# A change to a kernel

A Trainium2 kernel in raw Bass. Each change is traced through the code before it is run; then its result is given, and at the end why.

## The inputs

From the reference program:

~~~python
D_MODEL = 1024
BATCH = 1
SEQ = 512
DEPTH = 2
GRID_W = 64
Q_BLOCK = 128
N_BRANCHES = 4
BRANCH_WIDTH = 256
A_Q_HEADS = 4
A_KV_HEADS = 2
A_HEAD_DIM = 64
ROPE_THETA = 10000.0
SSM_HEADS = 4
SSM_HEAD_DIM = 64
SSM_GROUPS = 2
SSM_STATE = 128
SSM_CONV = 5
SSM_CHUNK = 128
DIFF_HEADS = 4
DIFF_QK_DIM = 32
DIFF_V_DIM = 64
REL_BUCKETS = 32
REL_MAX_DIST = 128
SGU_GROUPS = 4
SGU_GROUP_DIM = 64
SGU_CHUNK = 128
N_EXPERTS = 16
EC_CAPACITY = 2
D_FF_EXPERT = 1024
PLE_DIM = 256
EPS = 1e-6
IN_SIZES = (
    A_Q_HEADS * A_HEAD_DIM, A_KV_HEADS * A_HEAD_DIM, A_KV_HEADS * A_HEAD_DIM,
    SSM_HEADS * SSM_HEAD_DIM, SSM_HEADS * SSM_HEAD_DIM,
    SSM_GROUPS * SSM_STATE, SSM_GROUPS * SSM_STATE, SSM_HEADS, SSM_HEADS,
    DIFF_HEADS * 2 * DIFF_QK_DIM, DIFF_HEADS * 2 * DIFF_QK_DIM, DIFF_HEADS * DIFF_V_DIM,
    2 * SGU_GROUPS * SGU_GROUP_DIM,
)
IN_WIDTH = sum(IN_SIZES)
CONV_CH = SSM_HEADS * SSM_HEAD_DIM + 2 * SSM_GROUPS * SSM_STATE
HEAD_DIM = 64
BLOCK = 128
def setup_inputs(seed=0):
    out = dict(first_inputs(seed))
    for name, value in second_inputs(seed + 1).items():
        if name != "x":
            out[name + "_2"] = value
    return out
def setup_inputs(seed=0):
    import zlib
    import numpy as np
    out = dict(_drawn_inputs(seed))
    spreads = {}
    factors = {'g_qnorm': 8.0,
     'g_knorm': 8.0,
     'd_skip': 3.976,
     'g_sgu': 2.807,
     'b_spatial': 2.767,
     'g_ple': 4.825,
     'norm_g_2': 8.0,
     'b_ada_2': 6.608,
     'sinks_2': 64.0,
     'w_br_a_2': 2.898,
     'w_br_b_2': 2.775}
    for name, (base, spread) in spreads.items():
        noise = np.random.default_rng([zlib.crc32(name.encode()), seed]).standard_normal(out[name].shape)
        drawn = base * np.exp(spread * noise) if base else spread * noise
        out[name] = __import__('jax').numpy.asarray(drawn.astype(out[name].dtype))
    for name, factor in factors.items():
        out[name] = (out[name] * factor).astype(out[name].dtype)
    return out
~~~

## The kernel

This version passes the check below. Parts that the changes do not touch are left out, as marked.

~~~python
from contextlib import ExitStack
import math
import numpy as np
import concourse.bass as bass
from concourse import mybir
F32 = mybir.dt.float32
F32R = mybir.dt.float32r
ACT = mybir.ActivationFunctionType
ALU = mybir.AluOpType
AX_X = mybir.AxisListType.X
P = 128
S = 512
NT = S // P
D = 1024
# ... lines 15 to 20 left out
Z_Z, Z_XBC, Z_DT = 512, 768, 1536
# ... lines 22 to 42 left out
class Signals:
    def __init__(self, nc, ctx):
        self.banks = [{n: ctx.enter_context(nc.semaphore(f"{n}_{b}")) for n in SIGNALS} for b in range(2)]
# ... lines 46 to 60 left out
def mixer_kernel(nc, a, out):
    with ExitStack() as ctx:
# ... lines 63 to 66 left out
        X = sb("residual", [P, NT, D])
# ... lines 68 to 88 left out
        R = sb("branches", [P, 7680])
        work_at = (nc.sbuf_base + 31) // 32 * 32
        T = sb("work", [P, 6144])
# ... lines 92 to 95 left out
        small = sb("small", [P, 640])
# ... lines 97 to 112 left out
        skew = nc.dram_tensor("skew_scratch", (4, P * 1025), F32, kind="Internal").ap()
        bias_rows = nc.dram_tensor("bias_scratch", (4, 1024), F32, kind="Internal").ap()
# ... lines 115 to 119 left out
        def load_constants():
            s = signals.stage()
            onehot, rel = T[0:32, 0:1024], small[0:32, 0:4]
            rows = T[0:4, 2048:3072].rearrange("p (b n) -> p b n", b=2)
            with nc.Block() as block:
                @block.sync
                def _(e):
# ... lines 127 to 131 left out
                    e.dma_start(bias_rows.rearrange("h (b n) -> h b n", b=2), rows).then_inc(s["stored"], 16)
                    e.wait_ge(s["stored"], 16)
                    e.wait_ge(s["landed_0"], 32)
                @block.tensor
                def _(e):
# ... lines 137 to 140 left out
                def _(e):
                    for c in range(2):
                        e.wait_ge(s["stage_c"], c + 1)
                        e.activation(rows[:, c, :], PS[0:4, c, :], ACT.Copy).then_inc(s["stage_b"], 1)
# ... lines 145 to 166 left out
        def scaled_hi(e, s, n, scale_col):
            for j in range(n):
                e.wait_ge(s["turned"], j + 1)
                e.activation(T_hi[:, j, :], PS[:, j % 4, :], ACT.Copy, scale=scale_col[:, j:j + 1]).then_inc(s["turned_taken_scalar"], 1)
# ... lines 171 to 188 left out
        def norm_stage(loads, scale_col, bias_col=None, experts_of=None, save=False, slabs=None, ple=None):
# ... lines 190 to 192 left out
            with nc.Block() as block:
                @block.sync
                def _(e):
# ... lines 196 to 200 left out
                    if save:
                        e.dma_start(x_saved.rearrange("(t p) d -> p t d", p=P), X[:, :, :]).then_inc(s["stored"], 16)
# ... lines 203 to 210 left out
                    if save:
                        e.wait_ge(s["stored"], 16)
                @block.scalar
                def _(e):
# ... lines 215 to 224 left out
                    for t in range(2, NT):
                        e.activation(U[:, t, :], X[:, t, :], ACT.Copy, scale=rstd[:, t:t + 1]).then_inc(s["scaled_by_scalar"], 1)
# ... lines 227 to 239 left out
                def _(e):
# ... lines 241 to 247 left out
                    e.tensor_scalar(var, ssq, 1.0 / D, EPS, ALU.mult, ALU.add).then_inc(s["var_ready"], 1)
# ... lines 249 to 264 left out
                def _(e):
# ... lines 266 to 293 left out
        x_pad = R[:, 0:6 * 516].rearrange("p (c n) -> p c n", c=6)
        xc = R[:, 4096:7168].rearrange("p (c n) -> p c n", c=6)
        dt_land = R[:, 7168:7232]
# ... lines 297 to 299 left out
        def front_stage(l):
            s = signals.stage()
            Z = z_view(IN1)
            decay = X[:, :, :].rearrange("p t d -> p (t d)").rearrange("p (d t h n) -> p d t h n", d=2, t=NT, h=4)
            xw = R[:, 0:2048].rearrange("p (d t n) -> p d t n", d=2, t=NT)
            prev = R[:, 2048:4096].rearrange("p (d t n) -> p d t n", d=2, t=NT)
            th = T[:, 0:1024].rearrange("p (b n) -> p b n", b=2)
            Y = T[:, 0:1024].rearrange("p (t n) -> p t n", t=NT)
            spread = T[:, 1024:3072].rearrange("p (b h n) -> p b h n", b=4, h=4)
            zs = T[:, 1024:2048].rearrange("p (t n) -> p t n", t=NT)
            off = T[:, 2048:3072].rearrange("p (b n) -> p b n", b=4)
# ... lines 311 to 317 stand in the diff
            dt_row, dtb, alog, ea = small[:, 40:56], small[:, 40:48], small[:, 48:56], small[:, 56:64]
            dtx = small[:, 64:96].rearrange("p (t c) -> p t c", t=NT)
            sp = small[:, 96:128].rearrange("p (t c) -> p t c", t=NT)
            dta = small[:, 160:192].rearrange("p (t c) -> p t c", t=NT)
            delta = small[:, 512:544].rearrange("p (t c) -> p t c", t=NT)
            acs = small[:, 544:576].rearrange("p (d t h) -> p d t h", d=2, t=NT)
            r_last = small[:, 576:608].rearrange("p (d t h) -> p d t h", d=2, t=NT)
# ... lines 325 to 335 stand in the diff
            def by_channel(q):
                return q < 3 or q >= 9
            def first_step(q):
                return 2 * q if q < 3 else 6 + 4 * (q - 3) if q < 9 else 30 + 2 * (q - 9)
# ... lines 340 to 346 left out
                return ap.rearrange("p (h n) -> p h n", h=4)
            def spread_h(ap):
                return ap.unsqueeze(2).to_broadcast([P, 4, 64])
            with nc.Block() as block:
# ... lines 351 to 386 stand in the diff
                    e.dma_start(gate_saved[l, :].rearrange("(p j) -> p j", p=P), ada[:, 16:24]).then_inc(s["stored"], 16)
                    load_late(1)
                    e.wait_ge(s["side_landed"], 64)
                    e.wait_ge(s["stored"], 48)
                @block.tensor
                def _(e):
                    def channels(q, h):
# ... lines 394 to 399 left out
                        for k in range(KD):
                            for m, (w, x) in enumerate(((hi, T_hi), (lo, T_hi), (hi, T_lo))):
                                ins = e.matmul(PS[:, o % 4, :], w[:, k, :], x[:, k, :], start=k == 0 and m == 0, stop=k == KD - 1 and m == 2)
                        ins.then_inc(s["dense_ready"], 1)
                    def tokens(q, t):
# ... lines 405 to 410 left out
                        for k in range(4):
                            for m, (x, w) in enumerate(((T_hi, hi), (T_hi, lo), (T_lo, hi))):
                                ins = e.matmul(PS[:, o % 4, :], x[:, 4 * kh + k, t * P:(t + 1) * P], w[:, k, :], start=kh == 0 and k == 0 and m == 0, stop=kh == 1 and k == 3 and m == 2)
                        ins.then_inc(s["dense_ready"], 1)
                    def steps_of_dt():
                        e.wait_ge(s["lo_ready"], 1)
                        for k in range(KD):
                            for m, (w, x) in enumerate(((dt_hi, T_hi), (dt_lo, T_hi), (dt_hi, T_lo))):
                                ins = e.matmul(PS[0:8, 7, :], w[:, k, :], x[:, k, :], start=k == 0 and m == 0, stop=k == KD - 1 and m == 2)
                        ins.then_inc(s["side_ready"], 1)
                    def turn_dt():
                        e.wait_ge(dt_taken, 1)
                        for t in range(NT):
                            ins = e.transpose(PS[:, 6, t * 8:(t + 1) * 8], dt_T[:, t * P:(t + 1) * P], ident[0:8, 0:8])
# ... lines 425 to 461 left out
                    def outputs(t):
# ... lines 463 to 527 left out
                def _(e):
# ... lines 529 to 535 left out
                    def evict(o):
                        e.wait_ge(s["dense_ready"], step_of_tile(o) + 1)
                        src = PS[:, o % 4, :]
                        t = (o - 6) % 4
                        if o < 6:
                            e.activation(x_pad[:, o, 2:514], src, ACT.Copy).then_inc(s["dense_scalar"], 1)
                        elif o < 10:
                            e.activation(Z[:, t, Z_Z:Z_Z + 256], src[:, 0:256], ACT.Copy, scale=0.5)
                            e.activation(Z[:, t, C_V:C_V + 256], src[:, 256:512], ACT.Copy).then_inc(s["dense_scalar"], 1)
                        elif o < 14:
                            e.activation(Z[:, t, A_QK:A_QK + 512], src, ACT.Copy).then_inc(s["dense_scalar"], 1)
                        elif o < 18:
                            e.activation(Z[:, t, D_UV:D_UV + 512], src, ACT.Copy).then_inc(s["dense_scalar"], 1)
                        else:
                            e.activation(Z[:, o - 18, C_Q:C_Q + 512], src, ACT.Copy).then_inc(s["dense_scalar"], 1)
# ... lines 551 to 555 left out
                    def tanh(c):
# ... lines 557 to 559 left out
                        e.activation(th[:, c % 2, :], xc[:, c, :], ACT.Tanh).then_inc(s["tanh_done"], 1)
# ... lines 561 to 564 left out
                        e.wait_ge(s["gate_done"], t + 1)
                        if t:
                            e.wait_ge(s["squares_ready"], t)
                        e.activation(junk, Y[:, t, :], ACT.Square, accum_out=ssq[:, t:t + 1]).then_inc(s["squares_ready"], 1)
# ... lines 569 to 574 stand in the diff
                    e.activation(dt_T, PS[0:8, 7, :], ACT.Copy).then_inc(dt_taken, 1)
                    evict(0)
                    e.wait_ge(s["stage_a"], 1)
                    e.activation(sp, dtx, ACT.Abs).then_inc(s["scalar_step"], st.add("scalar_step"))
                    e.wait_ge(s[st.name], st.value)
                    e.activation(sp, sp, ACT.Exp, scale=-1.0).then_inc(s["scalar_step"], st.add("scalar_step"))
                    e.wait_ge(s[st.name], st.value)
                    e.activation(sp, sp, ACT.Ln, bias=1.0).then_inc(s["stage_b"], 1)
                    evict(1)
                    evict(2)
# ... lines 585 to 587 left out
                    evict(3)
                    for i in range(4):
                        decay_exp(i)
                    evict(4)
# ... lines 592 to 594 left out
                    evict(5)
# ... lines 596 to 598 left out
                    e.activation(to_end, to_end, ACT.Exp).then_inc(s["exp_done"], 1)
                    e.activation(r_last, r_last, ACT.Exp).then_inc(s["exp_done"], 1)
                    e.activation(acs, acs, ACT.Exp).then_inc(s["exp_done"], 1)
# ... lines 602 to 604 left out
                    evict(6)
                    for t in range(NT):
                        take_tokens(t)
                    evict(7)
                    evict(8)
                    to_hi(6)
                    evict(9)
                    e.wait_ge(s["dense_scalar"], 10)
                    e.activation(zs, Z[:, :, Z_Z:Z_Z + 256], ACT.Tanh).then_inc(s["gate_ready"], 1)
                    to_hi(7)
                    evict(10)
                    evict(11)
                    to_hi(8)
                    evict(12)
                    square(0)
                    evict(13)
                    square(1)
                    to_hi(9)
                    square(2)
                    square(3)
# ... lines 625 to 636 stand in the diff
                    e.memset(x_pad[:, :, 514:516], 0.0).then_inc(s["pool_ready"], 1)
                    for i, (d, t) in enumerate(pairs):
                        v = decay[:, d, t, :, :]
                        e.wait_ge(s["stage_h"], i + 1)
                        e.tensor_tensor(v, v, delta[:, t, 4 * d:4 * d + 4].unsqueeze(2).to_broadcast([P, 4, P]), ALU.mult).then_inc(s["stage_done"], 1)
                        if d:
                            both = decay[:, 0, t, :, :]
                            e.wait_ge(s["stage_done"], i + 1)
                            e.tensor_tensor(both, both, v, ALU.add).then_inc(s["pool_ready"], 1)
                    e.wait_ge(s["xc_ready"], 6)
                    for t in range(NT):
                        e.wait_ge(s["turned_taken_scalar"], t + 1)
                        e.tensor_tensor(h4(Y[:, t, :]), h4(tok[:, t, 0:256]), spread_h(dskip), ALU.mult).then_inc(s["pool_ready"], 1)
                @block.vector
                def _(e):
                    st = Tally()
                    def inner(ins):
                        ins.then_inc(s["vector_step"], st.add("vector_step"))
                    def after_inner():
                        e.wait_ge(s["vector_step"], st.counts["vector_step"])
# ... lines 657 to 665 left out
                    def take_rows(i):
                        d, t = pairs[i]
                        rows = PS[:, 4 + (i + 1) % 4, :].rearrange("p (h n) -> p h n", h=4)
                        last = 0 if d else P - 1
                        e.wait_ge(s["stage_g"], i + 1)
                        inner(e.tensor_copy(r_last[:, d, t, :], rows[:, :, last]))
                        for h in range(4):
                            ins = e.scalar_tensor_tensor(decay[:, d, t, h, :], rows[:, h, :], acs[:, d, t, h:h + 1], neg_ge if d else neg_le, ALU.subtract, ALU.add)
# ... lines 674 to 679 stand in the diff
                            inner(e.tensor_scalar(xc[:, c, :], x_pad[:, c, 0:512], cw[:, c, 0:1], cw[:, c, 5:6], ALU.mult, ALU.add))
                        for k in range(1, 5):
                            for c in (c0, c0 + 1):
# ... lines 683 to 697 left out
                    def use_gram(t):
                        e.wait_ge(s["gram_ready"], t + 1)
                        e.wait_ge(s["pool_ready"], 3 + t)
# ... lines 701 to 706 left out
                    def carry():
                        e.wait_ge(s["product_ready"], 4)
                        for d, order in ((0, (0, 1, 2, 3)), (1, (3, 2, 1, 0))):
                            inner(e.tensor_copy(prev[:, d, order[1], :], PS[:, state_bank[order[0]], d * 256:(d + 1) * 256]))
                            for n in (1, 2):
                                now, nxt = order[n], order[n + 1]
                                after_inner()
                                inner(e.tensor_tensor(h4(tmp), h4(prev[:, d, now, :]), spread_h(r_last[:, d, now, :]), ALU.mult))
                                after_inner()
                                inner(e.tensor_tensor(prev[:, d, nxt, :], tmp, PS[:, state_bank[now], d * 256:(d + 1) * 256], ALU.add))
                            after_inner()
                        e.sem_inc(s["product_taken"], 1)
                    def take_output(t):
# ... lines 720 to 723 left out
                        e.wait_ge(s["pool_ready"], 7 + t)
# ... lines 725 to 728 left out
                        after_inner()
                        e.wait_ge(s["output_taken"], t + 1)
                        for d in parts:
                            inner(e.tensor_tensor(y, y, off[:, 2 * (t % 2) + d, :], ALU.add))
                            after_inner()
                        e.tensor_tensor(y, y, zs[:, t, :], ALU.mult).then_inc(s["gate_done"], 1)
                    e.wait_ge(s["hi_ready"], 1)
                    e.tensor_tensor(dt_lo[:, :, :], dt_land.rearrange("p (k n) -> p k n", k=KD), dt_hi[:, :, :].bitcast(F32), ALU.subtract).then_inc(s["lo_ready"], 1)
                    to_lo(1)
# ... lines 738 to 743 stand in the diff
                    inner(e.scalar_tensor_tensor(delta, dtx, 0.0, sp, ALU.max, ALU.add))
                    after_inner()
                    e.scalar_tensor_tensor(dta, delta, -1.0, ea.unsqueeze(1).to_broadcast([P, NT, 8]), ALU.mult, ALU.mult).then_inc(s["stage_c"], 1)
# ... lines 747 to 749 left out
                    e.wait_ge(s["pool_ready"], 2)
# ... lines 751 to 754 left out
                    after_inner()
# ... lines 756 to 772 left out
                    after_inner()
# ... lines 774 to 778 left out
                    e.wait_ge(s["exp_done"], 3)
                    for d in range(2):
                        inner(e.tensor_tensor(to_end[:, d, :, :], to_end[:, d, :, :], delta[:, :, 4 * d:4 * d + 4], ALU.mult))
                    after_inner()
# ... lines 783 to 786 left out
                    use_gram(1)
                    to_lo(6)
                    use_gram(2)
                    use_gram(3)
# ... lines 791 to 796 stand in the diff
                    for t in range(1, NT):
                        take_output(t)
                    e.wait_ge(s["squares_ready"], NT)
                    e.tensor_scalar(var, ssq, 1.0 / 256, EPS, ALU.mult, ALU.add).then_inc(s["var_ready"], 1)
                    to_lo(9)
                    e.wait_ge(s["root_ready"], 1)
                    inner(e.reciprocal(rstd, root))
# ... lines 804 to 820 stand in the diff
        def embedding_stage(l):
            s = signals.stage()
            sg = T[:, 0:2048].rearrange("p (b n) -> p b n", b=4)
            tmp = T[:, 2048:4096].rearrange("p (b n) -> p b n", b=4)
            with nc.Block() as block:
                @block.sync
                def _(e):
                    signals.zero_other(e)
                    for kh in range(2):
# ... lines 830 to 832 left out
                        if not kh:
                            e.dma_start(ple_side[:, :, :], ple_side_w(l, 1)).then_inc(s["side_landed"], 16)
                @block.tensor
                def _(e):
                    for q in range(2):
                        for kh in range(2):
                            if q or kh:
                                e.wait_ge(s["lo_ready"], 2 * q + kh)
                            for t in range(NT):
                                if q and kh == 0:
                                    e.wait_ge(s["exp_done"], t + 1)
                                exact_products(e, PS[:, t, :], t, kh, kh, 512).then_inc(s["product_ready"], 1)
                            if q and kh == 0:
                                e.wait_ge(s["side_landed"], 16)
# ... lines 847 to 852 left out
                def _(e):
                    def sigmoids(q):
                        for t in range(NT):
# ... lines 856 to 858 left out
                            e.activation(sg[:, t, :], PS[:, t, :], ACT.Sigmoid).then_inc(s["exp_done"], 1)
# ... lines 860 to 869 left out
                def _(e):
# ... lines 871 to 874 left out
                    def add(q):
                        for t in range(NT):
                            d = X[:, t, q * 512:(q + 1) * 512]
                            e.wait_ge(s["exp_done"], NT * q + t + 1)
# ... lines 879 to 909 left out
        def route_stage(l):
# ... lines 911 to 918 left out
            with nc.Block() as block:
                @block.sync
                def _(e):
# ... lines 922 to 926 left out
                def _(e):
# ... lines 928 to 945 left out
                def _(e):
# ... lines 947 to 949 left out
                    e.activation(aff, aff, ACT.Exp).then_inc(s["exp_done"], 1)
# ... lines 951 to 953 left out
                def _(e):
                    e.memset(ones_row, 1.0).then_inc(s["pool_ready"], 1)
                @block.vector
                def _(e):
# ... lines 958 to 966 left out
                    e.wait_ge(s["exp_done"], 1)
# ... lines 968 to 982 left out
                    e.wait_ge(s["pool_ready"], 1)
# ... lines 984 to 993 left out
        def expert_stage(l, gain_col):
# ... lines 995 to 1000 left out
            with nc.Block() as block:
                @block.sync
                def _(e):
# ... lines 1004 to 1018 left out
                def _(e):
# ... lines 1020 to 1026 left out
                    def pair(i2, par, last):
# ... lines 1028 to 1053 left out
                        e.wait_ge(s["pool_ready"], i + 1)
# ... lines 1055 to 1070 left out
                    e.sem_inc(s["stage_h"], 8)
# ... lines 1072 to 1078 left out
                def _(e):
                    with e.Fori(0, n_pairs) as i:
# ... lines 1081 to 1087 left out
                        e.wait_ge(s["pool_ready"], i + 1)
                        e.activation(result_hi[:, :, :], PS[:, 4:6, :], ACT.Copy, scale=slot_weight).then_inc(s["output_taken"], 1)
                @block.vector
                def _(e):
# ... lines 1092 to 1096 left out
                    def pair(i, last):
# ... lines 1098 to 1100 left out
                        ins.then_inc(s["pool_ready"], 1)
# ... lines 1102 to 1126 left out
        def layer2_stage(l):
            s = signals.stage()
            Xf = X[:, :, :].rearrange("p t d -> p (t d)")
# ... lines 1130 to 1148 left out
            side_landed = [s["side_landed_0"], s["side_landed_1"]]
# ... lines 1150 to 1334 left out
            with nc.Block() as block:
                @block.sync
                def _(e):
                    signals.zero_other(e)
                    for q in range(slabs):
                        if q == 3:
                            e.dma_start(sink_row, a["sinks_2"][l, :].partition_broadcast(P)).then_inc(s["inputs_loaded"], 16)
# ... lines 1342 to 1345 left out
                        if 0 <= lag < 12:
                            for g in (2 * lag, 2 * lag + 1):
                                if g >= 2:
                                    e.wait_ge(s["side_ready"], g - 1)
                                e.dma_start(side[:, g % 2, :, :], a["w_sides_2"][l, g, :, :, :]).then_inc(side_landed[g % 2], 16)
                        if q == slabs - 4:
                            e.wait_ge(s["output_taken"], 8)
                            e.dma_start(X[:, :, :], x_saved.rearrange("(t p) d -> p t d", p=P)).then_inc(s["x_loaded"], 16)
                            e.dma_start(row_out, gate_saved[l, :].partition_broadcast(P)).then_inc(s["x_loaded"], 16)
                @block.tensor
                def _(e):
# ... lines 1357 to 1361 left out
                    def dense(i):
# ... lines 1363 to 1404 left out
                        if kind == "gate":
                            g, n = st["g"], st["n"]
                            e.wait_ge(side_landed[g % 2], 16 * (g // 2 + 1))
# ... lines 1408 to 1416 left out
                    def logits(h):
# ... lines 1418 to 1422 left out
                        for kb in (0, 1, 3, 2):
# ... lines 1424 to 1426 left out
                            first = cols(kb, kb).start
# ... lines 1428 to 1447 left out
                    def attend(j):
                        def turn_probs(x):
                            for hh in range(2):
                                u = unit(x, hh)
                                e.wait_ge(s["probs_ready"], u + 1)
# ... lines 1453 to 1501 left out
                def _(e):
# ... lines 1503 to 1510 left out
                    def merged_to_hi(c):
                        e.wait_ge(s["gate_done"], KD + c + 1)
                        e.activation(merged2_hi[:, c, :], merged2[:, c, :], ACT.Copy, scale=0.5).then_inc(s["merged_hi"], 1)
# ... lines 1514 to 1517 left out
                    def evict(i):
                        if i < 0 or i in evicted:
                            return
                        evicted.add(i)
                        st = steps[i]
                        kind, b = st["kind"], i % 2
                        if kind not in ("silu", "gate") and st["by"] != "S":
                            return
                        e.wait_ge(s["dense_ready"], i + 1)
                        if kind == "copy":
                            e.activation(st["dst"], PS[0:st["rows"], b, :], ACT.Copy, scale=st["scale"]).then_inc(s["dense_scalar"], 1)
                        elif kind == "tok":
                            e.activation(st["dst"], PS[:, b, 0:256], ACT.Copy).then_inc(s["dense_scalar"], 1)
                        elif kind == "turn_bv":
                            e.activation(bv, PS[:, b, :].rearrange("p (t n) -> p t n", t=NT), ACT.Copy).then_inc(s["dense_scalar"], 1)
                        elif kind == "silu":
                            if st["before"] is not None:
                                e.wait_ge(s["dense_vector"], st["before"])
                            e.activation(th[:, st["n"] % 2, :], PS[:, b, :], ACT.Tanh, scale=0.5).then_inc(s["dense_scalar"], 1)
                        elif kind == "dots":
                            j, n = st["j"], (st["t"] + 1) * P
                            if j >= 2:
                                e.wait_ge(s["relu_used"], j - 1)
                            e.activation(relu[:, j % 2, 0:n], PS[:, b, 0:n], ACT.Relu).then_inc(s["dense_scalar"], 1)
                        elif kind == "gate":
                            g = st["g"]
                            if 2 <= g < KD + 2:
                                e.wait_ge(s["gate_used"], g - 1)
                            elif g >= KD + 2:
                                e.wait_ge(s["gate_done"], g - 1 - KD)
                            e.activation(sg[:, g % 2, :], PS[:, b, :], ACT.Tanh, scale=0.5).then_inc(s["dense_scalar"], 1)
                            if g > 16:
                                merged_to_hi(g - 17)
                            if g == 23:
                                merged_to_hi(7)
                    def front(h):
# ... lines 1554 to 1563 left out
                        e.activation(v, v, ACT.Exp, scale=-1.0).then_inc(s["scalar_step"], st_.add("scalar_step"))
# ... lines 1565 to 1569 left out
                    def attend(j):
                        def exps(x):
# ... lines 1572 to 1575 left out
                            for hh in range(2):
# ... lines 1577 to 1580 left out
                                e.activation(Pr[:, u % 4, 0:n], Sl[:, u % 4, 0:n], ACT.Exp, bias=nmax[:, u:u + 1], accum_out=rsum[:, u:u + 1]).then_inc(s["exp_done"], 1)
# ... lines 1582 to 1608 left out
                def _(e):
# ... lines 1610 to 1617 left out
                    def inner(ins):
                        ins.then_inc(s["vector_step"], st_.add("vector_step"))
# ... lines 1620 to 1623 left out
                    def evict(i):
# ... lines 1625 to 1633 left out
                        if kind == "copy":
                            if st["scale"] == 1.0:
                                e.tensor_copy(st["dst"], PS[0:st["rows"], b, :]).then_inc(s["dense_vector"], 1)
                            else:
                                e.tensor_scalar(st["dst"], PS[0:st["rows"], b, :], st["scale"], None, ALU.mult).then_inc(s["dense_vector"], 1)
# ... lines 1639 to 1660 left out
                        elif kind == "turn_iw":
                            e.tensor_scalar(small[:, 8:24], PS[:, b, 0:16], 4 ** -0.5 * 64 ** -0.5, None, ALU.mult).then_inc(s["dense_vector"], 1)
# ... lines 1663 to 1713 left out
                    def attend(j):
# ... lines 1715 to 1719 left out
                        def normalize(x):
# ... lines 1721 to 1723 left out
                            e.wait_ge(s["exp_done"], u + 2)
# ... lines 1725 to 1732 left out
                            for hh in range(2):
                                e.tensor_scalar(Pr[:, (u + hh) % 4, 0:n], Pr[:, (u + hh) % 4, 0:n], rinv[:, u + hh:u + hh + 1], None, ALU.mult).then_inc(s["probs_ready"], 1)
                        def maxima(x):
# ... lines 1736 to 1742 left out
                            for hh in range(2):
                                e.wait_ge(s["logits_ready"], u + hh + 1)
                                if x >= 2:
                                    e.wait_ge(s["exp_done"], u + hh - 3)
# ... lines 1747 to 1763 left out
                    def pick(r):
                        t, first = rounds[r]
# ... lines 1766 to 1797 left out
        def late_stage(l):
            s = signals.stage()
            Z = z_view(IN1)
# ... lines 1801 to 1818 left out
            side_landed = [s["side_landed_0"], s["side_landed_1"]]
# ... lines 1820 to 1910 left out
            with nc.Block() as block:
                @block.sync
                def _(e):
                    signals.zero_other(e)
                    def load_side(q):
                        n, c = branch_of[q // 4], q % 4
                        e.dma_start(side[:, q % 2, :, :], a["w_branch"][l, n, :, c * 256:(c + 1) * 256].rearrange("(k p) n -> p k n", p=P)).then_inc(side_landed[q % 2], 16)
                    def load_slab(q):
                        e.dma_start(ring_land[:, q % 3, :], late_slab(l, q)).then_inc(landed[q % 3], 16)
                    e.dma_start(qk_gain, a["g_qk"][l, :].partition_broadcast(P).rearrange("p (h d) -> p h d", h=6)).then_inc(s["inputs_loaded"], 16)
                    e.dma_start(rope, a["c_rope"].rearrange("c (t p) n -> p c t n", p=P)).then_inc(s["inputs_loaded"], 16)
                    load_side(0)
                    e.dma_start(ws, a["w_spatial"][l, :, :, :].rearrange("g t n -> t g n")).then_inc(s["stored"], 16)
                    e.dma_start(bs, a["b_spatial"][l, :, :]).then_inc(s["stored"], 16)
                    e.dma_start(sgu_gain, a["g_sgu"][l, :].partition_broadcast(P)).then_inc(s["stored"], 16)
                    e.dma_start(lam_v, a["lambdas"][l, :].partition_broadcast(P).rearrange("p (i n) -> p i n", i=4)).then_inc(s["stored"], 16)
                    e.dma_start(lam_init, a["c_lam"][l, :].partition_broadcast(P)).then_inc(s["stored"], 16)
                    e.dma_start(diff_gain, a["g_diff"][l, :].partition_broadcast(P)).then_inc(s["stored"], 16)
                    load_side(1)
                    for h in range(4):
                        src = skew[h:h + 1, 0:P * 1024].rearrange("a (p c) -> (a p) c", p=P)[:, 127:127 + 896]
                        e.dma_start(bias_tiles[:, h, :], src).then_inc(s["side_landed"], 16)
# ... lines 1933 to 1942 left out
                def _(e):
# ... lines 1944 to 1948 left out
                    def dense(i):
# ... lines 1950 to 1976 left out
                        if kind == "gate":
                            g, n, q = st["g"], st["n"], st["slab"]
                            e.wait_ge(side_landed[q % 2], 16 * (q // 2 + 1))
# ... lines 1980 to 1990 left out
                    def attend(j):
                        def turn_probs(x):
                            if x < 8:
                                for hh in range(2):
                                    u = 2 * x + hh
                                    e.wait_ge(s["probs_ready"], u + 1)
# ... lines 1997 to 2002 left out
                            e.wait_ge(s["probs_ready"], per_unit(x))
# ... lines 2004 to 2024 left out
                        def logits(x):
# ... lines 2026 to 2030 left out
                            if 0 < x <= 8:
                                e.wait_ge(s["exp_done"], 2 * x)
# ... lines 2033 to 2049 left out
                def _(e):
# ... lines 2051 to 2058 left out
                    def merged_to_hi(c):
                        e.wait_ge(s["merged_sum"], c + 1)
                        e.activation(merged_hi[:, c, :], sums[:, c, :], ACT.Copy, scale=0.5).then_inc(s["merged_hi"], 1)
                    def evict(i):
                        if i < 0 or i in evicted:
                            return
                        evicted.add(i)
                        st = steps[i]
                        if st["by"] != "S":
                            return
                        e.wait_ge(s["dense_ready"], i + 1)
                        if st["kind"] == "turn":
                            e.activation(st["dst"], PS[:, i % 2, :], ACT.Copy).then_inc(s["dense_scalar"], 1)
                        else:
                            g = st["g"]
                            if g >= 2:
                                e.wait_ge(s["gate_done"], g - 1)
                            e.activation(sg[:, g % 2, :], PS[:, i % 2, :], ACT.Tanh, scale=0.5).then_inc(s["dense_scalar"], 1)
                            if g > 24:
                                merged_to_hi(g - 25)
                            if g == 31:
                                merged_to_hi(7)
# ... lines 2081 to 2142 left out
                def _(e):
                    st_ = Tally()
                    evicted, last = set(), -1
                    def inner(ins):
                        ins.then_inc(s["vector_step"], st_.add("vector_step"))
                    def after_inner():
                        e.wait_ge(s[st_.name], st_.value)
# ... lines 2150 to 2155 left out
                    def evict(i):
                        if i < 0 or i in evicted:
                            return
                        evicted.add(i)
                        st = steps[i]
                        kind, b = st["kind"], i % 2
                        if kind == "gate":
                            g, c = st["g"], st["c"]
                            v = sg[:, g % 2, :]
                            e.wait_ge(s["dense_scalar"], st["taken"][1])
                            e.wait_ge(s["side_ready"], g + 1)
                            if g < KD:
                                e.scalar_tensor_tensor(sums[:, c, :], v, 1.0, PS[:, 7, :], ALU.add, ALU.mult).then_inc(s["gate_used"], 1)
                                e.wait_ge(s["gate_used"], g + 1)
                                e.sem_inc(s["gate_done"], 1)
                                return
                            e.scalar_tensor_tensor(v, v, 1.0, PS[:, 7, :], ALU.add, ALU.mult).then_inc(s["gate_used"], 1)
                            if g > 24:
                                merged_to_lo(g - 25)
                            e.wait_ge(s["gate_used"], g + 1)
                            e.tensor_tensor(sums[:, c, :], sums[:, c, :], v, ALU.add).then_inc(s["gate_done"], 1)
                            if g >= 24:
                                e.wait_ge(s["gate_done"], g + 1)
                                e.sem_inc(s["merged_sum"], 1)
                            if g == 31:
                                merged_to_lo(7)
                            return
                        if st["by"] != "V":
                            return
                        e.wait_ge(s["dense_ready"], i + 1)
                        if kind == "turn":
                            e.tensor_copy(st["dst"], PS[:, b, :]).then_inc(s["dense_vector"], 1)
                        elif kind == "spatial":
                            g = st["g"]
                            u = Z[:, :, D_UV + g * 64:D_UV + (g + 1) * 64]
                            e.scalar_tensor_tensor(u, PS[:, b, 0:256].rearrange("p (t n) -> p t n", t=NT), bs[:, g:g + 1], u, ALU.add, ALU.mult).then_inc(s["dense_vector"], 1)
                        else:
                            d = X[:, st["t"], (st["i"] // 4) * 256:(st["i"] // 4 + 1) * 256]
                            if st["i"] == 0:
                                e.wait_ge(s["x_loaded"], 16)
                            e.tensor_tensor(d, d, PS[:, b, 0:256], ALU.add).then_inc(s["dense_vector"], 1)
# ... lines 2197 to 2217 left out
                                    e.tensor_scalar(Pr[:, (u + hh) % 4, :], Pr[:, (u + hh) % 4, :], rinv[:, u + hh:u + hh + 1], None, ALU.mult).then_inc(s["probs_ready"], 1)
# ... lines 2219 to 2222 left out
                            e.scalar_tensor_tensor(Pr[:, u % 4, :], Pr[:, u % 4 + 1, :], extra[:, one], Pr[:, u % 4, :], ALU.mult, ALU.add).then_inc(s["probs_ready"], 1)
# ... lines 2224 to 2340 left out
        def row_norm_stage(gain_name, store):
# ... lines 2342 to 2345 left out
            with nc.Block() as block:
                @block.sync
                def _(e):
# ... lines 2349 to 2359 left out
                def _(e):
# ... lines 2361 to 2368 left out
                def _(e):
# ... lines 2370 to 2378 left out
        def clear_stage():
            s = signals.stage()
            with nc.Block() as block:
                @block.sync
                def _(e):
# ... lines 2384 to 2409 left out
def shape_constants():
# ... lines 2411 to 2424 left out
    rows, cols = np.floor(pos / 64), pos % 64
# ... lines 2426 to 2441 left out
def kernel(**inputs):
# ... lines 2443 to 2453 left out
    b_ada = laid["b_ada_2"]
# ... lines 2455 to 2505 left out
~~~

## The check

Each version is built for the chip and then run in the instruction-level simulator with its race detector on. The run must end, and the outputs must be finite and agree with the reference within bounds. A version can fail by a data race, a semaphore race, a deadlock, NaN or inf, wrong values, a read of memory that it has not written, or a refusal by the build. The simulator fills memory that was never written with NaN and refuses most reads of bytes that still belong to an earlier tile.

## Change 1, to the kernel above

~~~diff
--- before.py
+++ after.py
@@ -311,7 +311,7 @@
             ssm_row, dskip, gain = T[:, 3072:3332], T[:, 3072:3076], T[:, 3076:3332]
             junk, tmp = T[:, 3332:3588], T[:, 3588:3844]
             tok = T[:, 4096:6144].rearrange("p (t n) -> p t n", t=NT)
-            dt_T = Z[0:8, 0, Z_XBC:Z_XBC + 512]
+            dt_T = T[0:8, 3332:3844]
             dt_taken = s["relu_used"]
             cwb = small[:, 0:36]
             cw = cwb.rearrange("p (c k) -> p c k", c=6)
@@ -325,11 +325,21 @@
             to_end = small[:, 608:640].rearrange("p (d t h) -> p d t h", d=2, t=NT)
             ssq, var, root, rstd = (small[:, 8 * i + 328:8 * i + 332] for i in range(4))
             Xf = X[:, :, :].rearrange("p t d -> p (t d)")
-            places = [R[:, D * n:D * (n + 1)] for n in range(6)] + [Xf[:, D * n:D * (n + 1)] for n in range(4)]
-            c_row, c_tanh = T[:, 4096:5120], T[:, 5120:6144]
+            rows = [Z[:, n, 1024:2048] for n in range(3)]
+            X_of, R_of = (lambda n: Xf[:, D * n:D * (n + 1)]), (lambda n: R[:, D * n:D * (n + 1)])
+            places_a = rows + [T[:, 5120:6144]]
+            places_b = rows + [X_of(n) for n in (2, 3)]
+            places_c = rows + [R_of(n) for n in range(5)]
+            places_d = [R_of(n) for n in (5, 6)] + [X_of(n) for n in range(4)] + [T[:, 5120:6144]]
+            c_row, c_tanh = Z[:, 3, 1024:2048], T[:, 4096:5120]
+            c_ready = s["probs_ready"]
             ada, b_ada, g_ada = small[:, 352:376], small[:, 376:400], small[:, 400:408]
             ada_landed = [s["landed_0"], s["landed_1"]]
-            ada_groups = [(g, range(5 * g, min(5 * g + 5, 24))) for g in range(5)]
+            ada_groups = [(0, places_a, ada_landed[0], 64), (4, places_b, ada_landed[1], 80), (9, places_c, ada_landed[0], 192), (17, places_d, ada_landed[1], 192)]
+            def load_ada(e, g, places):
+                first, group, sem, _ = ada_groups[g]
+                for n in places:
+                    e.dma_start(group[n], a["w_ada_T"][l, first + n, :, :]).then_inc(sem, 16)
             landed = [s["slab_landed_0"], s["slab_landed_1"], s["slab_landed_2"]]
             pairs = [(d, t) for d in range(2) for t in range(NT)]
             state_bank = (6, 7, 4, 5)
@@ -351,36 +361,36 @@
                 @block.sync
                 def _(e):
                     signals.zero_other(e)
+                    e.dma_start(c_row, a["c_2"][0, :].partition_broadcast(P)).then_inc(s["stored"], 16)
                     e.dma_start(cwb, a["conv_wb"][l, :, :]).then_inc(s["inputs_loaded"], 16)
                     e.dma_start(dt_row, a["dt_row"][l, :].partition_broadcast(P)).then_inc(s["inputs_loaded"], 16)
                     e.dma_start(ssm_row, a["ssm_row"][l, :].partition_broadcast(P)).then_inc(s["inputs_loaded"], 16)
                     e.dma_start(b_ada, a["b_ada_2"][l, :, :]).then_inc(s["inputs_loaded"], 16)
                     e.dma_start(g_ada, a["norm_g_2"][l, :, :]).then_inc(s["inputs_loaded"], 16)
-                    for h in range(4):
-                        e.dma_start(skew[h:h + 1, :].rearrange("a (p c) -> (a p) c", p=P)[:, 0:1024], bias_rows[h, :].partition_broadcast(P)).then_inc(s["side_landed"], 16)
+                    load_ada(e, 0, range(4))
                     def load_slab(q):
                         e.wait_ge(s["dense_ready"], last_step(q - 3) + 1)
                         e.dma_start(ring_land[:, q % 3, :], a["w_front"][l, q, :, :]).then_inc(landed[q % 3], 16)
-                    def load_ada(g, outputs):
-                        for j in outputs:
-                            e.dma_start(places[5 * (g % 2) + j - 5 * g], a["w_ada_T"][l, j, :, :]).then_inc(ada_landed[g % 2], 16)
                     def load_late(q):
                         e.wait_ge(s["dense_ready"], last_step(8 + (q + 1) % 3) + 1)
                         e.dma_start(ring_land[:, q, :], late_slab(l, q)).then_inc(slot_loaded[3 + q], 16)
-                    for q in range(3, 10):
+                    load_slab(3)
+                    e.wait_ge(s["merged_sum"], 1)
+                    load_ada(e, 1, range(3))
+                    for h in range(4):
+                        e.dma_start(skew[h:h + 1, :].rearrange("a (p c) -> (a p) c", p=P)[:, 0:1024], bias_rows[h, :].partition_broadcast(P)).then_inc(s["side_landed"], 16)
+                    for q in range(4, 9):
                         load_slab(q)
+                    e.wait_ge(s["pool_ready"], 6)
+                    load_ada(e, 1, range(3, 5))
+                    load_slab(9)
+                    e.wait_ge(s["merged_sum"], 2)
+                    load_ada(e, 2, range(3))
                     e.wait_ge(s["output_ready"], NT)
-                    e.dma_start(c_row, a["c_2"][0, :].partition_broadcast(P)).then_inc(s["stored"], 16)
-                    load_ada(*ada_groups[0])
+                    load_ada(e, 2, range(3, 8))
                     load_slab(10)
-                    load_ada(*ada_groups[1])
-                    e.wait_ge(s["merged_sum"], 1)
-                    load_ada(*ada_groups[2])
+                    load_ada(e, 3, range(7))
                     load_late(2)
-                    e.wait_ge(s["merged_sum"], 2)
-                    load_ada(*ada_groups[3])
-                    e.wait_ge(s["merged_sum"], 3)
-                    load_ada(*ada_groups[4])
                     load_late(0)
                     e.wait_ge(s["merged_ready"], 1)
                     e.dma_start(modulation_saved[l, :, :], ada[:, 0:16]).then_inc(s["stored"], 16)
@@ -569,6 +579,8 @@
                     e.activation(dt_hi[:, :, :], dt_land.rearrange("p (k n) -> p k n", k=KD), ACT.Copy).then_inc(s["hi_ready"], 1)
                     to_hi(1)
                     to_hi(2)
+                    e.wait_ge(s["stored"], 16)
+                    e.activation(c_tanh, c_row, ACT.Tanh, scale=0.5).then_inc(c_ready, 1)
                     e.wait_ge(s["inputs_loaded"], 80)
                     e.activation(ea, alog, ACT.Exp).then_inc(s["scalar_step"], st.add("scalar_step"))
                     e.wait_ge(s["side_ready"], 1)
@@ -625,12 +637,13 @@
                     e.wait_ge(s["var_ready"], 1)
                     e.activation(root, var, ACT.Sqrt).then_inc(s["root_ready"], 1)
                     to_hi(10)
-                    evict(14)
-                    evict(15)
-                    e.wait_ge(s["stored"], 16)
-                    e.activation(c_tanh, c_row, ACT.Tanh, scale=0.5).then_inc(s["exp_done"], 1)
-                    for o in range(16, 22):
+                    for o in range(14, 18):
                         evict(o)
+                    e.wait_ge(s["merged_sum"], 3)
+                    for o in range(18, 21):
+                        evict(o)
+                    e.wait_ge(s["merged_sum"], 4)
+                    evict(21)
                 @block.gpsimd
                 def _(e):
                     e.memset(x_pad[:, :, 0:2], 0.0).then_inc(s["pool_ready"], 1)
@@ -674,6 +687,13 @@
                             if h < 3:
                                 inner(ins)
                         ins.then_inc(s["stage_f"], 1)
+                    def ada_sums(g):
+                        first, group, sem, landed_by = ada_groups[g]
+                        e.wait_ge(sem, landed_by)
+                        for n, v in enumerate(group):
+                            inner(e.tensor_tensor_reduce(v, v, c_row, 0.5, 0.0, ALU.mult, ALU.add, ada[:, first + n:first + n + 1]))
+                        after_inner()
+                        e.sem_inc(s["merged_sum"], 1)
                     def conv(c0):
                         e.wait_ge(s["dense_scalar"], c0 + 2)
                         for c in (c0, c0 + 1):
@@ -738,6 +758,10 @@
                     to_lo(2)
                     e.wait_ge(s["inputs_loaded"], 80)
                     inner(e.tensor_scalar(cwb, cwb, 0.5, None, ALU.mult))
+                    e.wait_ge(c_ready, 1)
+                    inner(e.scalar_tensor_tensor(c_row, c_tanh, 1.0, c_row, ALU.add, ALU.mult))
+                    after_inner()
+                    ada_sums(0)
                     e.wait_ge(s["side_ready"], 2)
                     e.tensor_tensor(dtx, PS[:, 6, 0:32].rearrange("p (t c) -> p t c", t=NT), dtb.unsqueeze(1).to_broadcast([P, NT, 8]), ALU.add).then_inc(s["stage_a"], 1)
                     e.wait_ge(s["stage_b"], 1)
@@ -791,6 +815,7 @@
                     e.wait_ge(s["gate_ready"], 1)
                     inner(e.scalar_tensor_tensor(zs, zs, 1.0, Z[:, :, Z_Z:Z_Z + 256], ALU.add, ALU.mult))
                     to_lo(7)
+                    ada_sums(1)
                     carry()
                     take_output(0)
                     to_lo(8)
@@ -804,17 +829,9 @@
                     after_inner()
                     for t in range(NT):
                         inner(e.scalar_tensor_tensor(Z[:, t, Z_XBC:Z_XBC + 256], Y[:, t, :], rstd[:, t:t + 1], gain, ALU.mult, ALU.mult))
+                    ada_sums(2)
                     to_lo(10)
-                    e.wait_ge(s["exp_done"], 4)
-                    inner(e.scalar_tensor_tensor(c_row, c_tanh, 1.0, c_row, ALU.add, ALU.mult))
-                    after_inner()
-                    for g, outputs in ada_groups:
-                        e.wait_ge(ada_landed[g % 2], 16 * (5 * (g // 2) + len(outputs)))
-                        for j in outputs:
-                            v = places[5 * (g % 2) + j - 5 * g]
-                            inner(e.tensor_tensor_reduce(v, v, c_row, 0.5, 0.0, ALU.mult, ALU.add, ada[:, j:j + 1]))
-                        after_inner()
-                        e.sem_inc(s["merged_sum"], 1)
+                    ada_sums(3)
                     inner(e.tensor_tensor(ada, ada, b_ada, ALU.add))
                     after_inner()
                     e.scalar_tensor_tensor(ada[:, 8:16], ada[:, 8:16], 1.0, g_ada, ALU.add, ALU.mult).then_inc(s["merged_ready"], 1)
~~~

### Trace

1. The diff, hunk by hunk.
 - `dt_T` moves from `Z[0:8, 0, 768:1280]` to `T[0:8, 3332:3844]`, the bytes of `junk` and `tmp`.
 - `places` splits into `places_a` to `places_d` over Z rows, T, X and R. `c_row` moves to `Z[:, 3, 1024:2048]` and `c_tanh` to `T[:, 4096:5120]`. `probs_ready` becomes `c_ready`. The groups start at columns 0, 4, 9 and 17.
 - Sync queue: `c_row` is loaded first, the skew writes move later, and the ada loads spread out behind `merged_sum`, `pool_ready` and `output_ready`.
 - Scalar: the tanh of `c_row` moves early; `evict(18..20)` waits for `merged_sum` 3 and `evict(21)` for 4.
 - Vector: `ada_sums(g)` is defined and called at four places; the old final loop is removed.

2. Do the load counts match? Group 0 has 4 places: 64 on `landed_0`. Group 1 has 3 + 2: 80 on `landed_1`. Group 2 adds 8 to `landed_0`: 12 × 16 = 192. Group 3 adds 7 to `landed_1`: 12 × 16 = 192. Columns are 0-3, 4-8, 9-16 and 17-23, 24 in all. Could a later group's increment meet an earlier wait? Group 2 is issued after `merged_sum` 2, so after the 64 was consumed; group 3 comes later on the same queue, after the 80 was consumed. The Trainium skill's DMA page says only the full count proves landing, and each wait here is the full sum. The counts close.

3. `stored`: `c_row` gives 16, and the scalar waits for 16. The next increments follow `merged_ready`, and the end waits for 48 = 16 + 16 + 16. That closes. The removed `exp_done` increment goes with its removed wait for 4; the remaining three increments meet `wait_ge(s["exp_done"], 3)`.

4. Can the new waits deadlock? Sync waits for `merged_sum` 1 after `load_slab(3)`. `ada_sums(0)` needs `c_ready` and four loads already issued. `c_ready` follows `to_hi(2)` on scalar and needs only the first load. It progresses. For `merged_sum` 2, group 1's last two loads are issued after `pool_ready` 6 and before `load_slab(9)`, and `ada_sums(1)` precedes `carry()`. Nothing printed in the path to `pool_ready` 6 needs `carry()`. For `merged_sum` 3, group 2's loads need `output_ready` 4, which vector serves through `carry()` before `ada_sums(2)`. For `merged_sum` 4, `to_lo(10)` needs `to_hi(10)`, which scalar issues before `evict(14)`. No printed cycle.

5. Are X columns 2048:4096 free at `pool_ready` 6? That is `decay` with d = 1. Pool increments are two memsets, then one per `tensor_tensor(both, both, v, ALU.add)` for d = 1: values 3, 4, 5, 6. The sixth follows the last read of `v` for d = 1 by Pool. The printed readers after that use d = 0. Closed as printed.

6. Z rows 1024:2048: printed writes are `Z_Z` at 512:768, `Z_XBC` at 768:1024, and slices at `A_QK`, `D_UV`, `C_Q` and `C_V`, whose constants are left out. The guards on `evict(18..21)` fit `C_Q` overlapping those rows: `merged_sum` 3 frees rows 0-2 and `merged_sum` 4 frees `c_row`. The other offsets cannot be settled from printed lines.

7. T at 5120:6144 in `places_d` is `tok` for t = 2 and 3. Pool reads `tok[:, t, 0:256]` for `Y`, giving `pool_ready` 9 and 10. Is that read ordered before the load? Sync waits for `output_ready` 4 and, through `load_slab(10)`, `dense_ready` 26. The latter is tile 17's first half, in bank 1, which needs `evict(13)`; that stands after `square(0)`, so only `gate_done` 1 follows. Vector waits for `pool_ready` 10 only in `take_output(3)`, which the load does not wait for. The waits of `outputs(t)` are left out, so a race here is possible but not proved.

8. `dt_T` in T: scalar writes it, PE transposes it, and `side_ready` 2 reaches vector before `carry()` writes `tmp`; `junk` is written after `gate_done` 1, later still. The reuse is ordered. `c_tanh` and `places_a[3]` share `tok`'s bytes, and `tok` is filled after the convolution, which vector issues behind `ada_sums(0)`. Closed.

9. Where do the sums land? `ada = small[:, 352:376]`. The generator `small[:, 8 * i + 328:8 * i + 332] for i in range(4)` gives `ssq` 328:332, `var` 336:340, `root` 344:348, `rstd` 352:356. So `rstd` is the same four columns as `ada[:, 0:4]`. Was this safe before? The removed loop stood after the `gain` product that reads `rstd`, so `ada` was filled once `rstd` was dead.

10. Now in vector order: `ada_sums(0)` writes n = 0..3 to columns 352, 353, 354, 355. `ada_sums(1)` writes 356 to 360. After `take_output(3)`, `inner(e.reciprocal(rstd, root))` writes 352:356. Then `Z[:, t, Z_XBC...]` reads `rstd`, `ada_sums(2)` writes 361 to 368 and `ada_sums(3)` writes 369 to 375. Does any later write restore columns 352:356? Group 0 is called once, and `tensor_tensor(ada, ada, b_ada, ALU.add)` adds the bias to whatever stands there. No.

11. What is stored: `ada[:, 0:4]` holds `rstd` + `b_ada` rather than the projection + `b_ada`. `modulation_saved[l]` takes `ada[:, 0:16]`, so four of its 128-channel columns are wrong for all partitions, in each layer. The overwrite is on one engine, with `after_inner` between, so it is finite and not a race.

12. Ranking: the overwrite of `ada[:, 0:4]` by `rstd` is certain on every schedule; the `tok` load of step 7 hangs on left-out waits. The expected result is finite outputs that disagree with the reference, through a quarter of the saved modulation columns.

Verdict before the run: it gives wrong values (chance of passing: 4 in 100).

### Result

The version failed with a data race.

~~~text
RaceCondition: Single-core race (core 0)
WRITE(work) without proper synchronization with prior op READ(work) which is Pool instruction #22, but this WRITE is only synchronized with Pool instructions through #21. The current op is SDMA packets on HWDGE queue of SP (qSPDynamicHW) engines 0,1,2,3,4,5,6,7,8,9,10,11,12,13,14,15 (#52 on engine 0).
Prior Instruction I-1412 :  PL TensorTensor wait:S[turned_taken_scalar_1]>=3 out=[dt.float32@work_set+512:[[6144, 128], [1, 256]]] in=[dt.float32@work_set+5120:[[6144, 128], [1, 256]], dt.float32@work_set+3072:[[6144, 128], [1, 4], [0, 64]]] op=AluOpType.mult  update:S[pool_ready_1]++1
Current Instruction I-476 :  SP DMACopy out=[dt.float32@work_set+5120:[[6144, 128], [1, 1024]], R64[SP_bcreg0_lo:SP_bcreg0_hi]] in=[dt.float32@in_w_ada_T_set:R[SP_tmp_474][[1024, 128], [1, 1024]], R64[SP_bcreg0_lo:SP_bcreg0_hi]] queue=qSPDynamicHW mode=Copy oob_is_err=True cce_op=AluOpType.bypass single_packet=False ant_dge_precooked=True  update:S[landed_1_1]+=16
~~~

## Trying a fix

Step 7 suspected this race. I-476 loads `places_d[6]`; I-1412 is the Pool product for t = 2, giving `pool_ready` 9, and t = 3 gives 10. Sync must wait for 10. Steps 9 to 11 add a hidden fault: `rstd` must leave `ada[:, 0:4]` for the dead `var` columns.

~~~diff
--- before.py
+++ after.py
@@ -324,5 +324,5 @@
             r_last = small[:, 576:608].rearrange("p (d t h) -> p d t h", d=2, t=NT)
             to_end = small[:, 608:640].rearrange("p (d t h) -> p d t h", d=2, t=NT)
-            ssq, var, root, rstd = (small[:, 8 * i + 328:8 * i + 332] for i in range(4))
+            ssq, var, root, rstd = (small[:, 8 * i + 328:8 * i + 332] for i in (0, 1, 2, 1))
             Xf = X[:, :, :].rearrange("p t d -> p (t d)")
             rows = [Z[:, n, 1024:2048] for n in range(3)]
@@ -390,4 +390,5 @@
                     load_ada(e, 2, range(3, 8))
                     load_slab(10)
+                    e.wait_ge(s["pool_ready"], 10)
                     load_ada(e, 3, range(7))
                     load_late(2)
~~~

The two memsets, four sums and four products make `pool_ready` exactly 10, so the load follows both `tok` reads. Pool needs nothing from group 3, so no cycle is printed. `rstd` is written after `root_ready`, when the square root has read `var`, and takes no new columns. The remaining risk is a further race on Z rows, whose offsets and readers are partly left out; the run reached a late load without reporting one. Chance of passing: 78 in 100.

The patched version passed the check.

The pass confirms that both edits together satisfy the check; neither was tested alone, and the patched version was not run on a chip. It cures the race, and `rstd` no longer lands on `ada[:, 0:4]`. The wait also holds back the six group 3 loads into R and X. By the printed lines, only the load into `T[:, 5120:6144]` needs it, so it could stand just before that one; that placement was not run.

## Why change 1 failed

The deciding rule, from the Trainium skill's overview, is that engines are ordered only by semaphores. Before the change the bytes of `T[:, 5120:6144]` held `c_tanh`, which Scalar wrote after `square(3)`, hence behind `gate_done` 4, `take_output(3)` and its wait for `pool_ready` 10. The new load inherits none of that.

On a chip. The hazard is the same: the DMA can put weights over `tok` before Pool reads it; how often is not run.

The second fault is one of lifetime: a result kept for a later reader needs columns that nothing writes in between. The old loop filled `ada` after the last read of `rstd`; the change fills its first four columns before `rstd` is written.

The trace in hindsight. Step 7 found the pair but stopped at "possible but not proved", and step 12 then ranked it below the overwrite of `ada`. The printed waits on Sync's path give only t = 0 by `square(0)`. The message grants order through Pool instruction #21, the one before the product for t = 2, so left-out waits cover t = 1 as well. The wait that covers t = 2 and t = 3, `pool_ready` 7 + t, belongs to Vector's `take_output(2)` and `take_output(3)`, and no printed wait makes the load follow those. `output_ready` 4 runs ahead of the last `take_output`. Missing ordering stops the run at the DMA, whereas wrong values are compared only when outputs exist, so the ranking was wrong too.

The arithmetic of steps 9 to 11 holds. That second fault is real in the code, though no run carried it to its outcome.

To carry over. When a DMA destination is moved onto a buffer that another engine reads, list every reader and find, for the last one on each engine, a wait that the issuing queue itself passes or inherits. Rank a missing order above wrong values, since the race detector stops the run first.
